# A change to a kernel

A Trainium2 kernel in raw Bass. Each change is traced through the code before it is run; then its result is given, and at the end why.

## The inputs

From the reference program:

~~~python
D_MODEL = 1024
BATCH = 1
SEQ = 256
DEPTH = 2
CONV_WIDTH = D_MODEL // 2
CONV_GROUPS = 8
CONV_K = 3
HEAD_DIM = 64
ATT_WIDTH = D_MODEL - CONV_WIDTH
ATT_HEADS = ATT_WIDTH // HEAD_DIM
IN_WIDTH = 3 * CONV_WIDTH + 3 * ATT_WIDTH
MOBA_BLOCK = 256
MOBA_TOPK = 3
QUERY_CHUNK = 32
ROPE_THETA = 10000.0
N_GROUPS = 4
EXPERTS_PER_GROUP = 4
N_EXPERTS = N_GROUPS * EXPERTS_PER_GROUP
TOP_K_IN_GROUP = 2
D_FF_EXPERT = D_MODEL // 4
EPS = 1e-6
NEG = -1e30
kernel_name = "hymba_conv_moba_hmoe_adaln"
_drawn_inputs = setup_inputs
def setup_inputs(seed: int = 0) -> dict:
    key = jax.random.key(seed)
    ks = jax.random.split(key, 24)
    f32 = jnp.float32
    D, L = D_MODEL, DEPTH
    def nrm(k, shape, s):
        return jax.random.normal(k, shape, f32) * s
    x = jax.random.normal(ks[0], (BATCH, SEQ, D), f32)
    c = jax.random.normal(ks[1], (BATCH, D), f32)
    offset = jax.random.randint(ks[2], (BATCH, 1), 0, 4096, dtype=jnp.int32)
    positions = offset + jnp.arange(SEQ, dtype=jnp.int32)[None, :]
    return {
        "x": x,
        "c": c,
        "positions": positions,
        "norm1_g": 1.0 + nrm(ks[3], (L, D), 0.02),
        "norm2_g": 1.0 + nrm(ks[4], (L, D), 0.02),
        "w_ada": nrm(ks[5], (L, D, 6 * D), 0.5 * D ** -0.5),
        "b_ada": nrm(ks[6], (L, 6 * D), 0.02),
        "w_in": nrm(ks[7], (L, D, IN_WIDTH), D ** -0.5),
        "conv_w": nrm(ks[8], (L, CONV_K, CONV_WIDTH), CONV_K ** -0.5),
        "q_norm_g": 1.0 + nrm(ks[9], (L, HEAD_DIM), 0.02),
        "k_norm_g": 1.0 + nrm(ks[10], (L, HEAD_DIM), 0.02),
        "conv_out_g": 1.0 + nrm(ks[11], (L, CONV_WIDTH), 0.02),
        "attn_out_g": 1.0 + nrm(ks[12], (L, ATT_WIDTH), 0.02),
        "w_out": nrm(ks[13], (L, D, D), D ** -0.5),
        "w_router_group": nrm(ks[14], (L, D, N_GROUPS), D ** -0.5),
        "b_router_group": nrm(ks[15], (L, N_GROUPS), 0.01),
        "w_router_expert": nrm(ks[16], (L, D, N_EXPERTS), D ** -0.5),
        "b_router_expert": nrm(ks[17], (L, N_EXPERTS), 0.01),
        "w_gate": nrm(ks[18], (L, N_EXPERTS, D, D_FF_EXPERT), D ** -0.5),
        "w_up": nrm(ks[19], (L, N_EXPERTS, D, D_FF_EXPERT), D ** -0.5),
        "w_down": nrm(ks[20], (L, N_EXPERTS, D_FF_EXPERT, D), D_FF_EXPERT ** -0.5),
    }
def setup_inputs(seed=0):
    import zlib
    import numpy as np
    out = dict(_drawn_inputs(seed))
    spreads = {}
    factors = {'norm1_g': 4.453,
     'norm2_g': 4.272,
     'q_norm_g': 8.0,
     'k_norm_g': 8.0,
     'conv_out_g': 6.026,
     'attn_out_g': 6.671,
     'b_router_group': 6.695,
     'b_router_expert': 8.0}
    for name, (base, spread) in spreads.items():
        noise = np.random.default_rng([zlib.crc32(name.encode()), seed]).standard_normal(out[name].shape)
        drawn = base * np.exp(spread * noise) if base else spread * noise
        out[name] = __import__('jax').numpy.asarray(drawn.astype(out[name].dtype))
    for name, factor in factors.items():
        out[name] = (out[name] * factor).astype(out[name].dtype)
    return out
~~~

## The kernel

This version passes the check below. Parts that the changes do not touch are left out, as marked.

~~~python
from contextlib import ExitStack
import concourse.bass as bass
import numpy as np
from concourse import mybir
ALU = mybir.AluOpType
ACT = mybir.ActivationFunctionType
AX = mybir.AxisListType
F32 = mybir.dt.float32
F32R = mybir.dt.float32r
I32 = mybir.dt.int32
P = 128
EPS = 1e-6
# ... lines 13 to 16 left out
TWO_PI_B = 0.00193500518798828125
TWO_PI_C = 2 * np.pi - TWO_PI_A - TWO_PI_B
PI_IN = 3.1415925
# ... lines 20 to 25 stand in the diff
def trunk(nc, x, c, positions, norm1_g, norm2_g, w_ada, b_ada, w_in, conv_w, q_norm_g, k_norm_g,
          conv_out_g, attn_out_g, w_out, w_rg, b_rg, w_re, b_re, w_gate, w_up, w_down, out):
    _, S, D = x.shape
    L = norm1_g.shape[0]
    CW = conv_out_g.shape[1]
    AW = attn_out_g.shape[1]
    HD = q_norm_g.shape[1]
    H = AW // HD
    NE, _, F = w_gate.shape[1:]
# ... lines 35 to 37 left out
    T = S // P
    KD = D // P
    KC = CW // P
    HH = HD // 2
    SCALE = float(HD) ** -0.5
    assert (S, D, CW, AW, HD, F, NG, EG) == (256, 1024, 512, 512, 64, 256, 4, 4)
# ... lines 44 to 49 left out
    wout_v = w_out.rearrange("l (s k p) n -> l s p k n", s=2, k=KC)
    ada_v = w_ada.rearrange("l (p k) n -> l p k n", k=KD)
# ... lines 52 to 55 left out
    with ExitStack() as ctx:
        def sb(name, shape, dt=F32):
            return ctx.enter_context(nc.sbuf_tensor(name, shape, dt))
        def sem(name):
            return ctx.enter_context(nc.semaphore(name))
        ps = ctx.enter_context(nc.psum_tensor("ps", [P, 8, 512], F32))
        raw = sb("raw", [P, RAW, 2048])
# ... lines 63 to 67 left out
        act_hi = sb("act_hi", [P, KD, S], F32R)
        act_lo = sb("act_lo", [P, KD, S], F32R)
        tokmaj = sb("tokmaj", [P, T, D])
        qkT = sb("qkT", [P, 2, H // 2, S])
        v_sb = sb("v_sb", [P, T, AW])
        cbc = sb("cbc", [P, 2, KC, S])
        cb, cc = cbc[:, 0, :, :], cbc[:, 1, :, :]
# ... lines 75 to 81 left out
        ones = sb("ones", [P, P])
# ... lines 83 to 86 left out
        c_rep = sb("c_rep", [P, KD, 32])
# ... lines 88 to 102 left out
        before = sb("before", [P, P])
# ... lines 104 to 124 left out
        hg = (qkT[:, :, :, :].rearrange("p w c s -> p (w c) s"),
# ... lines 126 to 134 left out
        r_land = qkT[:, :, :, :].rearrange("p w c s -> p (w c s)")
        rg_in = r_land[:, 0:64].rearrange("p (l h n) -> p l h n", l=L, h=2)
        re_in = r_land[:, 64:320].rearrange("p (l h n) -> p l h n", l=L, h=2)
        stage = qkT[:, :, :, :].rearrange("p w c s -> p (w c s)")
# ... lines 139 to 149 left out
        raw_full = [sem(f"raw_full{r}") for r in range(RAW)]
# ... lines 151 to 157 left out
        lo_done = sem("lo_done")
        unit_used = sem("unit_used")
        const_ready = sem("const_ready")
# ... lines 161 to 166 stand in the diff
        mod_ready = sem("mod_ready")
        sq_done = sem("sq_done")
        rstd_sum = sem("rstd_sum")
# ... lines 170 to 190 left out
        pT_done = sem("pT_done")
        pT_ready = sem("pT_ready")
        pv_done = sem("pv_done")
# ... lines 194 to 199 stand in the diff
        yatt_sum = sem("yatt_sum")
        yatt_root = sem("yatt_root")
        yatt_ready = sem("yatt_ready")
# ... lines 203 to 250 left out
        chunks = [("A0", 0), ("A1", 0)]
        for l in range(L):
            chunks += [("G", l), ("M", l), ("A", l + 1)] if l + 1 < L else [("G1", l), ("M", l), ("G2", l)]
        chunk_of = {q: i for i, q in enumerate(chunks)}
# ... lines 255 to 261 stand in the diff
            return (n + 1) % RING
        stream = [("a", 0, k) for k in range(4)] + [("w", 0, 0), ("w", 0, 1)]
        stream += [("a", 1, 0), ("a", 1, 1), ("w", 0, 2), ("a", 1, 2), ("a", 1, 3)]
        for l in range(L):
            stream += [("w", l, u) for u in range(3 if l == 0 else 2, 11)]
            g, late = chunk_of[("G" if l + 1 < L else "G1", l)], chunk_of[("A", l + 1) if l + 1 < L else ("G2", l)]
            stream += [("a", g, k) for k in range(chunk_units[g])]
            stream += [("w", l, u) for u in range(11, 16)]
            stream += [("a", chunk_of[("M", l)], k) for k in range(KD)]
            stream += [("a", late, k) for k in range(chunk_units[late])]
# ... lines 272 to 282 left out
        ring_slot, landed = {}, {}
        counts, pos = [0] * RAW, 0
        for unit in stream:
            if unit[0] == "x":
                continue
            r = pos % RAW
            counts[r] += 32 if unit[0] == "g" or unit[0] == "a" and unit[1] < 2 else 16
            ring_slot[unit], landed[unit] = r, counts[r]
# ... lines 291 to 295 left out
        def _(sp):
            def load(unit):
                kind, l, i = unit
                r = ring_slot[unit]
                dst = raw[:, r, :]
                if kind == "a":
                    which, layer = chunks[l]
                    row = ada_v[layer, :, i, :]
                    if which in ("A0", "A1"):
                        c0 = 512 * int(which == "A1")
                        for j in range(2):
                            sp.dma_start(dst.rearrange("p (j v n) -> p j v n", j=2, v=2)[:, j, :, :],
                                         ada_v[layer, :, 2 * i + j, 0:2 * D].rearrange("p (v n) -> p v n", v=2)
                                         [:, :, c0:c0 + 512]).then_inc(raw_full[r], 16)
# ... lines 310 to 314 left out
                    elif which == "G":
# ... lines 316 to 319 left out
                    sp.dma_start(dst, src).then_inc(raw_full[r], 16)
                elif kind == "w" and i < 12:
                    blk, half = in_unit(i)
                    step = 2 if unit == ("w", 0, 0) else 4
                    for k0 in range(0, 4, step):
                        sp.dma_start(dst.rearrange("p (k n) -> p k n", k=4)[:, k0:k0 + step, :],
                                     win_v[l, :, 4 * half + k0:4 * half + k0 + step, blk * 512:(blk + 1) * 512]
                                     ).then_inc(w_rest if k0 else raw_full[r], 16)
                elif kind == "w":
                    s, half = (i - 12) // 2, i % 2
                    sp.dma_start(dst.rearrange("p (k n) -> p k n", k=2),
                                 wout_v[l, s, :, 2 * half:2 * half + 2, :]).then_inc(raw_full[r], 16)
                elif kind == "g":
                    e, h = i
                    parts = dst.rearrange("p (g k f) -> p g k f", g=2, k=4)
                    for g, w in enumerate((gate_v, up_v)):
                        sp.dma_start(parts[:, g, :, :], w[l, e, h]).then_inc(raw_full[r], 16)
                else:
                    sp.dma_start(dst.rearrange("p (k n) -> p k n", k=2), down_v[l, i]
# ... lines 339 to 345 stand in the diff
                elif kind == "g":
                    sp.wait_ge(gu_used, 2 * (NP * l + i[0] // 2) + i[1] + 1)
                else:
                    sp.wait_ge(down_used, 2 * (NP * l + i // 2 + 1))
            def extra_loads(l):
                sp.wait_ge(over_known, l + 1)
                with sp.If(sp.value_load(over_i[0:1, l:l + 1], min_val=0, max_val=1) > 0):
                    sp.wait_ge(gu_used, 2 * NP * (l + 1))
                    for e in range(NE):
                        for part in range(3):
                            sp.wait_ge(x_used, 3 * NE * l + 3 * e + part)
                            if part < 2:
                                dst = stage.rearrange("p (g k f) -> p g k f", g=2, k=4)
                                for g, w in enumerate((gate_v, up_v)):
                                    sp.dma_start(dst[:, g, :, :], w[l, e, part]).then_inc(x_full, 16)
                            else:
                                sp.dma_start(stage.rearrange("p (k n) -> p k n", k=2), down_v[l, e]
                                             ).then_inc(x_full, 16)
                with sp.Else():
                    sp.sem_inc(x_full, X_LOADS)
            sp.dma_start(c_col[:, :], c.rearrange("a (p k) -> (a p) k", k=KD)).then_inc(c_landed, 16)
            holder = [None] * RAW
            for unit in stream:
                if unit[0] == "x":
                    extra_loads(unit[1])
                    continue
                r = ring_slot[unit]
                if holder[r] is not None:
                    wait_free(holder[r])
                holder[r] = unit
                load(unit)
            for t in range(T):
                sp.wait_ge(res_ready, T * (L - 1) + t + 1)
                sp.dma_start(out_v[:, t, :], res[:, t, :]).then_inc(out_done, 16)
            sp.wait_ge(out_done, 16 * T)
        @block.gpsimd
        def _(pool):
# ... lines 383 to 389 left out
            pool.memset(ones[:, :], 1.0)
# ... lines 391 to 410 left out
            pool.wait_ge(ada_used, units_before[1])
# ... lines 412 to 426 left out
            for l in range(L - 1):
                pool.wait_ge(mod_sum, steps_before[chunk_of[("G", l)]])
# ... lines 429 to 440 left out
            for g, kind in enumerate(("G1", "G2")):
                pool.wait_ge(mod_sum, steps_before[chunk_of[(kind, L - 1)]])
# ... lines 443 to 453 left out
        def _(act):
# ... lines 455 to 468 left out
            def split_half(l, i):
                n = HALVES * l + i
                unit = ("w", l, i // 2)
                r = ring_slot[unit]
                act.wait_ge(raw_full[r], landed[unit])
                if n == 1:
                    act.wait_ge(w_rest, 16)
                if n >= RING:
                    act.wait_ge(unit_used, n - RING + 1)
                if l > 0 and i < RING and slot(n) < 3:
                    act.wait_ge(scatter_done, (NP + 1) * l)
                elif l > 0 and i == 2:
                    act.wait_ge(scatter_done, (NP + 1) * l - 2)
                act.activation(whi[:, slot(n), :], raw[:, r, (i % 2) * 1024:(i % 2 + 1) * 1024], ACT.Copy
                               ).then_inc(hi_done, 1)
            def split(l, u):
                split_half(l, 2 * u)
                split_half(l, 2 * u + 1)
            def ada_out(kind, l):
                q = chunk_of[(kind, l)]
                act.wait_ge(ada_used, units_before[q + 1])
                if q > 0:
                    act.wait_ge(mod_sum, steps_before[q])
                if kind == "M":
                    act.wait_ge(gate_full, 16 * (l + 1))
                act.activation(mod_rows[:, :], ps[:, 6, :], ACT.Copy).then_inc(mod_evac, 1)
# ... lines 495 to 537 left out
            for l in range(L):
# ... lines 539 to 572 left out
                split(l, 5)
                qk_out(0)
                split(l, 6)
                qk_out(1)
                split(l, 7)
# ... lines 578 to 581 left out
                act.activation(cb, ps[:, 2:4, :].rearrange("p a (b s) -> p (a b) s", s=S),
                               ACT.Copy).then_inc(proj_evac, 1)
                split(l, 8)
                split(l, 9)
                act.wait_ge(unit_used, n0 + 16)
                act.activation(cc, ps[:, 4:6, :].rearrange("p a (b s) -> p (a b) s", s=S),
                               ACT.Copy).then_inc(proj_evac, 1)
                split(l, 10)
                act.wait_ge(rw_ready, 1)
                for w in range(2):
                    act.wait_ge(qkT_done, 2 * l + w + 1)
                    bank = (0, 2)[w]
                    act.activation(qkT[:, w, :, :],
                                   ps[:, bank:bank + 2, :].rearrange("p a (b s) -> p (a b) s", s=S),
# ... lines 596 to 598 left out
                split(l, 11)
                split_half(l, 24)
                pT_out(0)
                pT_out(1)
                split_half(l, 25)
                exps(2)
                exps(3)
                split(l, 13)
                pT_out(2)
                pT_out(3)
                split_half(l, 28)
                act.wait_ge(yconv_ready, l + 1)
                act.activation(cb, cc, ACT.Square).then_inc(csq_ready, 1)
                act.wait_ge(unit_used, n0 + 24)
                act.activation(v_sb[:, :, :], ps[:, 4:6, :], ACT.Copy).then_inc(proj_evac, 1)
                act.wait_ge(csum_done, l + 1)
                act.activation(cb[:, 0, :], ps[:, 7, S:2 * S], ACT.Sqrt, scale=1.0 / CW,
                               bias=eps_col).then_inc(croot, 1)
                split_half(l, 29)
# ... lines 618 to 624 stand in the diff
                    ins = act.activation(hf[:, KC + j, :], ps[:, 4 + j // 2, (j % 2) * S:(j % 2 + 1) * S],
# ... lines 626 to 631 stand in the diff
                               ).then_inc(rstd_sum, 1)
                root(m, 0)
                act.wait_ge(row_added, 4 * l + 3)
# ... lines 635 to 648 left out
                for pair, bank in ((1, 5), (3, 1)):
                    act.wait_ge(xT_done, 4 * m + pair + 1)
                    for j in (2 * pair, 2 * pair + 1):
                        ins = act.activation(hf[:, j, :], ps[:, bank, (j % 2) * S:(j % 2 + 1) * S],
# ... lines 653 to 659 left out
                act.activation(logit4, ps[:, 4, 0:S], ACT.Copy).then_inc(rows_ready, 1)
                if l + 1 < L:
                    ada_out("A", l + 1)
                def piece_out(q, g):
                    act.wait_ge(gather_done, 4 * (NQ * l + q) + g + 1)
                    bank = g if q == 0 else 1
                    for j in range(2):
                        k = 2 * g + j
                        ins = act.activation(hg[q % 2][:, k, :], ps[:, bank, j * S:(j + 1) * S], ACT.Identity,
# ... lines 669 to 732 left out
        def _(dve):
# ... lines 734 to 743 left out
            def split_half(l, i):
                n = HALVES * l + i
                dve.wait_ge(hi_done, n + 1)
                dve.tensor_tensor(wlo[:, slot(n), :],
                                  raw[:, ring_slot[("w", l, i // 2)], (i % 2) * 1024:(i % 2 + 1) * 1024],
                                  whi[:, slot(n), :].bitcast(F32), ALU.subtract).then_inc(lo_done, 1)
            def split(l, u):
                split_half(l, 2 * u)
                split_half(l, 2 * u + 1)
# ... lines 753 to 756 left out
            def token_scale(m, t):
# ... lines 758 to 763 left out
                dve.tensor_scalar(dst, src, stat[:, t:t + 1], None, ALU.mult).then_inc(xn_ready[t], 1)
# ... lines 765 to 795 left out
            dve.tensor_tensor(r_sum[:, :], ident[:, 0:NR], ident[:, 32:32 + NR], ALU.add).then_inc(rsum_ready, 1)
# ... lines 797 to 807 left out
            def first_modulation(a):
                dve.wait_ge(mod_sum, a + 1)
                ks = slice(4 * a, 4 * a + 4)
                dve.tensor_tensor(mod_t[:, 0, :, ks], ps[:, 7, 0:8].rearrange("p (j v) -> p v j", v=2),
                                  mod_col[:, 0, ks, 0:2].rearrange("p j v -> p v j"), ALU.add).then_inc(mod_read, 1)
                dve.wait_ge(mod_read, a + 1)
# ... lines 814 to 816 left out
            def modulation(kind, l):
                h = 0 if kind == "A" else 1
                step = steps_before[chunk_of[(kind, l)]]
                dve.wait_ge(mod_sum, step + 1)
                dve.tensor_tensor(mod_t[:, h, :, :].rearrange("p v (a j) -> p v a j", a=2),
                                  ps[:, 7, 0:16].rearrange("p (j v a) -> p v a j", j=4, v=2),
                                  mod_col[:, h, :, 6 * l + 3 * h:6 * l + 3 * h + 2]
                                  .rearrange("p (a j) v -> p v a j", a=2), ALU.add).then_inc(mod_read, 1)
                dve.wait_ge(mod_read, step + 1)
                dve.scalar_tensor_tensor(out=mod_t[:, h, 1, :], in0=mod_t[:, h, 1, :], scalar=1.0,
                                         in1=mod_col[:, h, :, (6 + h) * L + l], op0=ALU.add, op1=ALU.mult
                                         ).then_inc(mod_ready, 1)
            def gate_row(kind, l):
                q = chunk_of[(kind, l)]
                width = 512 if kind == "G" else 256
                dve.wait_ge(ada_used, units_before[q + 1])
                dve.wait_ge(gate_bias, 32 * (L - 1) + 16 * (gates_before[q] - L + 2) if kind != "G" else 32 * (l + 1))
# ... lines 834 to 852 left out
            for l in range(L):
# ... lines 854 to 874 left out
                def head_squares(w):
# ... lines 876 to 880 left out
                    dve.tensor_reduce(stat[:, 4:36].rearrange("p (t w h) -> p w t h", t=T, w=2)[:, w, :, :],
                                      squares.rearrange("p (t h d) -> p t h d", t=T, d=HD),
                                      AX.X, ALU.add).then_inc(qk_sum, 1)
# ... lines 884 to 889 left out
                for t in range(T):
# ... lines 891 to 904 left out
                    ins = dve.tensor_tensor(q4[:, :, 1, :], xc[:, :, 1, :], xs[:, :, 0, :], ALU.add)
                    ins.then_inc(rope_done, 1)
                    dve.wait_ge(rope_done, T * l + t + 1)
                    split(l, 8 + t)
                split(l, 10)
                def softmax_max(u):
# ... lines 911 to 913 left out
                    link(dve.scalar_tensor_tensor(out=rows, in0=ps[:, b0:b0 + 2, 0:384], scalar=SCALE,
                                                  in1=mask[:, :].unsqueeze(1).to_broadcast([P, 2, 384]),
                                                  op0=ALU.mult, op1=ALU.add))
# ... lines 917 to 921 left out
                def heads_out(a):
                    dve.wait_ge(pv_done, 2 * l + a + 1)
                    dve.tensor_tensor(
# ... lines 925 to 927 left out
                        .to_broadcast([P, T, 4, HD]), ALU.mult).then_inc(yatt_raw, 1)
# ... lines 929 to 931 left out
                split(l, 11)
                dve.wait_ge(proj_evac, 5 * l + 4)
                dve.wait_ge(unit_used, n0 + 20)
                dve.tensor_tensor(cg[:, :, 2:S + 2], cc,
                                  ps[:, 4:6, :].rearrange("p a (b s) -> p (a b) s", s=S), ALU.mult
                                  ).then_inc(gated_done, 1)
                split(l, 12)
# ... lines 939 to 941 left out
                for j in range(KC):
                    taps = [mix_col[:, j, 2 * L + 3 * l + k:2 * L + 3 * l + k + 1] for k in range(3)]
                    link(dve.tensor_scalar(cc[:, j, :], cg[:, j, 0:S], taps[0], None, ALU.mult))
                    for k in (1, 2):
# ... lines 946 to 952 stand in the diff
                dve.wait_ge(croot, l + 1)
                link(dve.reciprocal(cb[:, 1, :], cb[:, 0, :]))
                for j in range(KC):
                    ins = dve.scalar_tensor_tensor(out=cc[:, j, :], in0=cc[:, j, :],
                                                   scalar=mix_col[:, j, l:l + 1], in1=cb[:, 1, :],
                                                   op0=ALU.mult, op1=ALU.mult)
                link(ins)
                link(dve.tensor_copy(act_hi[:, 0:KC, :], cc))
                dve.tensor_tensor(act_lo[:, 0:KC, :], cc, act_hi[:, 0:KC, :].bitcast(F32),
# ... lines 962 to 965 left out
                for t in range(T):
                    ins = dve.tensor_tensor_reduce(out=tokmaj[:, t, AW:2 * AW], in0=tokmaj[:, t, 0:AW],
                                                   in1=tokmaj[:, t, 0:AW], scale=1.0, scalar=0.0,
                                                   op0=ALU.mult, op1=ALU.add, accum_out=stat[:, t:t + 1])
                ins.then_inc(yatt_sum, 1)
                split_half(l, 29)
                dve.wait_ge(yatt_root, l + 1)
                link(dve.reciprocal(stat[:, 0:2], stat[:, 2:4]))
                for t in range(T):
# ... lines 975 to 987 stand in the diff
                    dve.tensor_tensor(res[:, t, cols], res[:, t, cols], tokmaj[:, t, cols], ALU.add
                                      ).then_inc(row_added, 1)
                m = 2 * l + 1
                dve.wait_ge(gate_full, 16 * (l + 1))
                dve.wait_ge(row_done, 2 * l + 1)
                residual(0, 0)
                residual(0, 1)
                dve.wait_ge(row_done, 2 * l + 2)
# ... lines 996 to 1001 stand in the diff
                link(square_sum(1, slice(512, D), stat[:, 61:62]))
                dve.wait_ge(sq_done, l + 1)
                dve.tensor_tensor(stat[:, 1:2], stat[:, 60:61], stat[:, 61:62], ALU.add).then_inc(rstd_sum, 1)
# ... lines 1005 to 1007 left out
                dve.tensor_scalar(tokmaj[:, 1, 0:512].rearrange("p (k q) -> p q k", k=4),
                                  res[:, 1, 0:512].rearrange("p (q k) -> p q k", k=4),
                                  stat[:, 1:2], None, ALU.mult).then_inc(xn_ready[1], 1)
                dve.wait_ge(mod_ready, m + 2)
                for pair, bank in ((0, 4), (2, 0)):
                    dve.wait_ge(xT_done, 4 * m + pair + 1)
                    for j in (2 * pair, 2 * pair + 1):
                        ins = dve.tensor_scalar(hf[:, j, :], ps[:, bank, (j % 2) * S:(j % 2 + 1) * S],
                                                mod_t[:, 1, 1, j:j + 1], mod_t[:, 1, 0, j:j + 1],
                                                ALU.mult, ALU.add)
# ... lines 1018 to 1028 left out
                link(dve.tensor_tensor(lg[:, :, :], ps[:, 5, 0:64].rearrange("p (t n) -> p t n", t=T)[:, :, 0:NR],
                                       r_b[:, l, :].unsqueeze(1).to_broadcast([P, T, NR]), ALU.add))
# ... lines 1031 to 1035 left out
                link(dve.tensor_tensor(tie, tie,
                                       tri[:, :, :].unsqueeze(1).to_broadcast([P, T * (NG + 1), EG, EG]),
                                       ALU.mult))
                link(dve.tensor_tensor(beat, beat, tie, ALU.add))
                link(dve.tensor_reduce(rnk[:, :, :].rearrange("p t n -> p (t n)")
                                       .rearrange("p (g e) -> p g e", e=EG), beat, AX.X, ALU.add))
# ... lines 1042 to 1044 left out
                dve.scalar_tensor_tensor(out=asg[:, :, :].rearrange("p t (g e) -> p t g e", e=EG),
                                         in0=rank_e, scalar=2.0, in1=in_group, op0=ALU.is_lt, op1=ALU.mult
# ... lines 1047 to 1135 left out
                with dve.If(dve.value_load(over_i[0:1, l:l + 1], min_val=0, max_val=1) > 0):
# ... lines 1137 to 1140 left out
                    x_link(dve.tensor_tensor(pick[:, 0, :, :], pick[:, 0, :, :], combine[:, :, :], ALU.mult))
                    for e in range(NE):
                        dve.wait_ge(x_sil, NE * l + e + 1)
                        for t in range(T):
                            ins = dve.scalar_tensor_tensor(out=hid[:, t, :], in0=ps[:, t, F:2 * F],
                                                           scalar=pick[:, 0, t, e:e + 1], in1=sil[:, t, :],
                                                           op0=ALU.mult, op1=ALU.mult)
                        ins.then_inc(x_hid, 1)
                    dve.wait_ge(x_used, 3 * NE * (l + 1))
                    for t in range(T):
                        x_link(dve.tensor_tensor(y_f.rearrange("p (a b) -> p a b", a=2), ps[:, 4 + 2 * t:6 + 2 * t, :],
                                                 gates[:, 1, :].rearrange("p (a b) -> p a b", a=2), ALU.mult))
                        dve.tensor_tensor(res[:, t, :], res[:, t, :], y_f, ALU.add).then_inc(x_added, 1)
# ... lines 1154 to 1163 left out
        def _(pe):
            def ada_acc(kind, l, ks):
                q = chunk_of[(kind, l)]
                if ks[0] == 0 and q > 0:
                    pe.wait_ge(mod_evac, steps_before[q])
                    if gates_before[q]:
                        pe.wait_ge(gate_row_ready, gates_before[q])
                for k in ks:
                    unit = ("a", q, k)
                    pe.wait_ge(raw_full[ring_slot[unit]], landed[unit])
                    if kind in ("G1", "G2"):
                        for j in range(2):
                            for i in range(4):
                                c0 = j * D + 256 * i
                                ins = pe.matmul(ps[32 * i:32 * i + 32, 6, 0:256], c_rep[:, 2 * k + j, :],
                                                raw[:, ring_slot[unit], c0:c0 + 256],
                                                start=(k == 0 and j == 0), stop=(k == 3 and j == 1),
                                                skip_group_check=True)
                        ins.then_inc(ada_used, 1)
                        continue
                    for i in range(4):
# ... lines 1185 to 1192 stand in the diff
                    pe.wait_ge(mod_read, a)
                for j in range(4):
                    ins = pe.matmul(ps[:, 7, 2 * j:2 * j + 2], mod_rows[:, j * P:(j + 1) * P], rowsel2[:, :],
                                    start=True, stop=True)
                ins.then_inc(mod_sum, 1)
            def ada_cols(kind, l):
                q = chunk_of[(kind, l)]
                pe.wait_ge(mod_evac, steps_before[q] + 1)
                if steps_before[q] > 0:
                    pe.wait_ge(mod_read, steps_before[q])
                for j in range(4):
                    rows = mod_rows[:, j * P:(j + 1) * P] if kind == "A" else mod_rows[:, j::4]
                    ins = pe.matmul(ps[:, 7, 4 * j:4 * j + 4], rows, rowsel[:, :], start=True, stop=True)
                ins.then_inc(mod_sum, 1)
            def spin(bank, n):
                for _ in range(n):
                    pe.matmul(ps[:, bank, 0:P], ident[:, :], ones[:, :], start=True, stop=True)
            def long_spin(bank, n):
                for _ in range(n):
                    pe.matmul(ps[:, bank, 0:384], ident[:, :], mask[:, :], start=True, stop=True)
            def first_transposes(banks):
                for t in range(T):
                    pe.wait_ge(xn_ready[t], 1)
                    for bank in banks:
                        for j in (2 * bank, 2 * bank + 1):
                            ins = pe.transpose(ps[:, bank, (j % 2) * S + t * P:(j % 2) * S + (t + 1) * P],
                                               tokmaj[:, t, j * P:(j + 1) * P], ident[:, :])
                        if t == T - 1:
                            ins.then_inc(xT_done, 1)
# ... lines 1222 to 1227 stand in the diff
                        if m % 2 and t == T - 1 and pair == 2:
                            pe.wait_ge(xn_upper, m // 2 + 1)
                        for j in (2 * pair, 2 * pair + 1):
                            ins = pe.transpose(ps[:, bank, (j % 2) * S + t * P:(j % 2) * S + (t + 1) * P],
# ... lines 1232 to 1243 left out
            ada_acc("A0", 0, range(0, 1))
            pe.wait_ge(lines_in, 16 * NLINES)
            for h in range(2):
                for k in range(KD):
                    rows = mod_lines[:, k * P:(k + 1) * P] if h == 0 else mod_lines[:, (k // 4) * 512 + k % 4:
                                                                                  (k // 4 + 1) * 512:4]
                    c0 = 8 * L * (KD * h + k)
                    pe.transpose(ps[:, 4, c0:c0 + 8 * L], rows, ident[0:8 * L, 0:8 * L])
            for j in range(KC):
                c0 = 16 * L * KD + 5 * L * j
# ... lines 1254 to 1256 left out
            ada_acc("A0", 0, range(1, 3))
            first_transposes((0, 1))
            ada_acc("A0", 0, range(3, 4))
# ... lines 1260 to 1262 left out
            for l in range(L):
# ... lines 1264 to 1287 left out
                for u in range(6):
# ... lines 1289 to 1293 left out
                    for half in range(2):
                        if i == 0:
                            pe.wait_ge(act_ready, 4 * l + 2 * part + half + 1)
# ... lines 1297 to 1342 left out
                for half in range(4):
                    in_half(12 + half, 4, 2 * half, True)
                gate_kind = "G" if l + 1 < L else "G1"
                half_units = chunk_units[chunk_of[(gate_kind, l)]] // 2
                ada_acc(gate_kind, l, range(0, half_units))
# ... lines 1348 to 1350 left out
                ada_acc(gate_kind, l, range(half_units, 2 * half_units))
# ... lines 1352 to 1355 left out
                for half in range(3):
                    in_half(16 + half, 4, 2 * half, True)
# ... lines 1358 to 1365 left out
                for half in range(3):
                    in_half(20 + half, 4, 2 * half, False)
                probs_T(2)
# ... lines 1369 to 1383 stand in the diff
                    for p, (pa, pw) in enumerate(PASSES):
                        for n in ns:
                            ins = pe.matmul(ps[:, 2 * t + n, :], acts[pa][:, k, t * P:(t + 1) * P],
                                            w[pw][:, n * 512:(n + 1) * 512], start=(k == 0 and p == 0),
                                            stop=(k == KD - 1 and p == 2))
                    return ins
                pe.wait_ge(ymc_ready, l + 1)
                pe.wait_ge(yatt_raw, 2 * (l + 1))
                for half in range(4):
# ... lines 1393 to 1400 stand in the diff
                                a0 = (j % 2) * S + t * P
                                ins = pe.transpose(ps[:, 4 + j // 2, a0:a0 + P], tokmaj[:, t, j * P:(j + 1) * P],
                                                   ident[:, :])
                        ins.then_inc(yT_done, 1)
                pe.wait_ge(yma_ready, l + 1)
# ... lines 1406 to 1414 stand in the diff
                if l + 1 < L:
                    ada_acc("A", l + 1, range(0, 4))
                else:
                    ada_acc("G2", l, range(0, 2))
                transposes(m, (4, 5, 0, 1))
                if l + 1 < L:
                    ada_acc("A", l + 1, range(4, 6))
                pe.wait_ge(rw_ready, 1)
                for k in range(KD):
# ... lines 1424 to 1429 left out
                    ins = pe.matmul(ps[i:i + 32, 4, 0:S], r_w[:, l, k, :], hf[:, k, :], start=(k < 4),
                                    stop=(k >= 4), skip_group_check=True)
# ... lines 1432 to 1439 left out
                if l + 1 < L:
                    ada_acc("A", l + 1, range(6, 8))
                    spin(7, 2)
                else:
                    ada_acc("G2", l, range(2, 4))
                    spin(7, 2)
                pe.wait_ge(asg_ready, l + 1)
                pe.matmul(ps[:, 5, 0:T * NE], before[:, :], asg[:, :, :].rearrange("p t e -> p (t e)"), start=True,
                          stop=False, skip_group_check=True)
                pe.matmul(ps[:, 5, NE:2 * NE], ones[:, :], asg[:, 0, :], start=False, stop=True,
                          skip_group_check=True).then_inc(place_done, 1)
                for t in range(T):
                    ins = pe.matmul(ps[:, 4, 64:64 + NE], ones[:, :], asg[:, t, :], start=(t == 0),
                                    stop=(t == T - 1))
                ins.then_inc(count_done, 1)
                if l + 1 < L:
                    ada_cols("A", l + 1)
# ... lines 1457 to 1469 left out
                def gate_up(p, h):
# ... lines 1471 to 1474 left out
                    for i in range(2):
                        unit = ("g", l, (2 * p + i, h))
                        pe.wait_ge(raw_full[ring_slot[unit]], landed[unit])
                        ws.append(raw[:, ring_slot[unit], :].rearrange("p (g k f) -> p g k f", g=2, k=4))
                    for kk in range(4):
# ... lines 1480 to 1482 left out
                        for i in range(2):
                            c0 = (p % 2) * P + i * SLOTS
                            ins = pe.matmul(ps[i * SLOTS:(i + 1) * SLOTS, 0, :], hg[p // 2 % 2][:, k, c0:c0 + SLOTS],
                                            ws[i][:, :, kk, :], start=(k == 0), stop=(k == KD - 1),
                                            skip_group_check=True)
# ... lines 1488 to 1494 left out
                def down(p):
# ... lines 1496 to 1498 left out
                    for i in range(2):
                        unit = ("d", l, 2 * p + i)
                        pe.wait_ge(raw_full[ring_slot[unit]], landed[unit])
# ... lines 1502 to 1579 left out
                with pe.If(pe.value_load(over_i[0:1, l:l + 1], min_val=0, max_val=1) > 0):
# ... lines 1581 to 1588 left out
                    for e in range(NE):
                        loads = X_LOADS * l + 16 * 5 * e
                        for half in range(2):
                            pe.wait_ge(x_full, loads + 32 * (half + 1))
# ... lines 1593 to 1621 left out
def kernel(**inputs):
# ... lines 1623 to 1626 left out
    for name in _INS:
        a = np.ascontiguousarray(inputs[name])
        arrays[f"in_{name}_dram"] = a
        args.append(nc.dram_tensor(f"in_{name}_dram", a.shape, mybir.dt.from_np(a.dtype),
                                   kind="ExternalInput").ap())
# ... lines 1632 to 1636 left out
~~~

## The check

Each version is built for the chip and then run in the instruction-level simulator with its race detector on. The run must end, and the outputs must be finite and agree with the reference within bounds. A version can fail by a data race, a semaphore race, a deadlock, NaN or inf, wrong values, a read of memory that it has not written, or a refusal by the build. The simulator fills memory that was never written with NaN and refuses most reads of bytes that still belong to an earlier tile.

## Change 1, to the kernel above

~~~diff
--- before.py
+++ after.py
@@ -20,6 +20,7 @@
 BIG = 4096.0
 RING = 6
 RAW = 10
+SUM_FROM = 4
 SLOTS = 64
 PAIR_BANK = (0, 2, 0, 2)
 PASSES = ((0, 0), (0, 1), (1, 0))
@@ -161,6 +162,7 @@
         rowsel_ready = sem("rowsel_ready")
         crep_ready = sem("crep_ready")
         ada_used = sem("ada_used")
+        acc_used = sem("acc_used")
         mod_evac = sem("mod_evac")
         mod_sum = sem("mod_sum")
         mod_read = sem("mod_read")
@@ -194,6 +196,7 @@
         yconv_ready = sem("yconv_ready")
         csq_ready = sem("csq_ready")
         csum_done = sem("csum_done")
+        csq_added = sem("csq_added")
         croot = sem("croot")
         ymc_ready = sem("ymc_ready")
         yatt_raw = sem("yatt_raw")
@@ -255,7 +258,10 @@
         steps_before = [sum(1 for kind, _ in chunks[:i] if kind[0] != "G") for i in range(len(chunks))]
         gates_before = [sum(1 for kind, _ in chunks[:i] if kind[0] == "G") for i in range(len(chunks))]
         chunk_units = [4 if kind in ("A0", "A1", "G1", "G2") else KD for kind, _ in chunks]
-        units_before = [sum(chunk_units[:i]) for i in range(len(chunks) + 1)]
+        pe_steps = [SUM_FROM + 1 if kind == "M" else n for (kind, _), n in zip(chunks, chunk_units)]
+        units_before = [sum(pe_steps[:i]) for i in range(len(chunks) + 1)]
+        sum_units = KD - SUM_FROM
+        acc = qkT[:, :, :, :].rearrange("p w c s -> p (w c s)")
         def in_unit(u):
             return (IN_ORDER[u % 3], u // 3) if u < 6 else (IN_ORDER[u // 2], u % 2)
         def slot(n):
@@ -339,7 +345,9 @@
                                  ).then_inc(raw_full[r], 16)
             def wait_free(unit):
                 kind, l, i = unit
-                if kind == "a":
+                if kind == "a" and chunks[l][0] == "M" and i >= SUM_FROM:
+                    sp.wait_ge(acc_used, sum_units * chunks[l][1] + i - SUM_FROM + 1)
+                elif kind == "a":
                     sp.wait_ge(ada_used, units_before[l] + i + 1)
                 elif kind == "w":
                     sp.wait_ge(lo_done, HALVES * l + 2 * i + 2)
@@ -618,7 +626,6 @@
                 act.wait_ge(yatt_sum, l + 1)
                 act.activation(stat[:, 2:4], stat[:, 0:2], ACT.Sqrt, scale=1.0 / AW,
                                bias=eps_col).then_inc(yatt_root, 1)
-                ada_out("M", l)
                 split_half(l, 30)
                 act.wait_ge(yT_done, l + 1)
                 for j in range(KC):
@@ -626,6 +633,7 @@
                                          ACT.Copy, scale=mix_col[:, j, L + l:L + l + 1])
                 ins.then_inc(yf_ready, 1)
                 split_half(l, 31)
+                ada_out("M", l)
                 m = 2 * l + 1
                 act.wait_ge(row_added, 4 * l + 2)
                 act.activation(tokmaj[:, 0, :], res[:, 0, :], ACT.Square, accum_out=stat[:, 0:1]
@@ -946,7 +954,12 @@
                         link(dve.scalar_tensor_tensor(out=cc[:, j, :], in0=cg[:, j, k:k + S], scalar=taps[k],
                                                       in1=cc[:, j, :], op0=ALU.mult, op1=ALU.add))
                 dve.tensor_tensor(cc, cc, cb, ALU.mult).then_inc(yconv_ready, 1)
-                split(l, 13)
+                split_half(l, 26)
+                dve.wait_ge(csq_ready, l + 1)
+                dve.tensor_tensor(cb[:, 0:2, :], cb[:, 0:2, :], cb[:, 2:4, :], ALU.add).then_inc(csq_added, 1)
+                dve.wait_ge(csq_added, 2 * l + 1)
+                dve.tensor_tensor(cb[:, 0, :], cb[:, 0, :], cb[:, 1, :], ALU.add).then_inc(csq_added, 1)
+                split_half(l, 27)
                 split_half(l, 28)
                 dve.wait_ge(exp_done, 4 * (l + 1))
                 link(dve.reciprocal(stat[:, 20:36], stat[:, 20:36]))
@@ -975,13 +988,26 @@
                     ins = dve.tensor_scalar(tokmaj[:, t, 0:AW], tokmaj[:, t, 0:AW], stat[:, t:t + 1], None,
                                             ALU.mult)
                 ins.then_inc(yatt_ready, 1)
+                def add_units(ks):
+                    for k in ks:
+                        unit = ("a", chunk_of[("M", l)], k)
+                        r = ring_slot[unit]
+                        dve.wait_ge(raw_full[r], landed[unit])
+                        if k == SUM_FROM:
+                            ins = dve.tensor_scalar(acc, raw[:, r, :], c_rep[:, k, 0:1], None, ALU.mult)
+                        else:
+                            dve.wait_ge(acc_used, sum_units * l + k - SUM_FROM)
+                            ins = dve.scalar_tensor_tensor(out=acc, in0=raw[:, r, :], scalar=c_rep[:, k, 0:1],
+                                                           in1=acc, op0=ALU.mult, op1=ALU.add)
+                        ins.then_inc(acc_used, 1)
+                add_units((4, 5))
                 split_half(l, 30)
-                modulation("M", l)
                 dve.wait_ge(yf_ready, l + 1)
                 link(dve.tensor_copy(act_hi[:, KC:KD, :], hf[:, KC:KD, :]))
                 dve.tensor_tensor(act_lo[:, KC:KD, :], hf[:, KC:KD, :], act_hi[:, KC:KD, :].bitcast(F32),
                                   ALU.subtract).then_inc(yma_ready, 1)
                 split_half(l, 31)
+                add_units((6, 7))
                 def residual(t, n):
                     cols = slice(n * 512, (n + 1) * 512)
                     link(dve.tensor_tensor(tokmaj[:, t, cols], ps[:, 2 * t + n, :], gates[:, 0, cols], ALU.mult))
@@ -996,6 +1022,7 @@
                 residual(1, 0)
                 dve.wait_ge(rstd_root, T * m + 1)
                 dve.reciprocal(stat[:, 0:1], stat[:, 2:3]).then_inc(rstd_ready, 1)
+                modulation("M", l)
                 dve.wait_ge(unit_used, n0 + 32)
                 residual(1, 1)
                 dve.wait_ge(row_added, 4 * l + 4)
@@ -1185,8 +1212,15 @@
                         row = 2 * k + i // 2 if q < 2 else k
                         ins = pe.matmul(ps[32 * i:32 * i + 32, 6, :], c_rep[:, row, :],
                                         raw[:, ring_slot[unit], i * 512:(i + 1) * 512],
-                                        start=(k == 0), stop=(k == chunk_units[q] - 1), skip_group_check=True)
+                                        start=(k == 0), stop=(kind != "M" and k == chunk_units[q] - 1),
+                                        skip_group_check=True)
                     ins.then_inc(ada_used, 1)
+            def ada_sum(l):
+                pe.wait_ge(acc_used, sum_units * (l + 1))
+                for i in range(4):
+                    ins = pe.matmul(ps[32 * i:32 * i + 32, 6, :], ones[:, 0:32], acc[:, i * 512:(i + 1) * 512],
+                                    start=False, stop=True, skip_group_check=True)
+                ins.then_inc(ada_used, 1)
             def first_cols(a):
                 pe.wait_ge(mod_evac, a + 1)
                 if a > 0:
@@ -1222,6 +1256,7 @@
             def transposes(m, banks=(0, 1, 2, 3)):
                 for t in range(T):
                     if m == 2 * L - 1 and t > 0:
+                        pe.wait_ge(mod_read, steps_before[chunk_of[("M", L - 1)]] + 1)
                         spin(7, 4)
                     pe.wait_ge(xn_ready[t], m + 1)
                     for pair, bank in enumerate(banks):
@@ -1369,15 +1404,13 @@
                 probs_T(3)
                 in_half(23, 4, 6, False)
                 ada_acc("M", l, range(0, 2))
-                pe.wait_ge(csq_ready, l + 1)
-                for j in range(KC):
-                    ins = pe.matmul(ps[:, 7, S:2 * S], ones[:, :], cb[:, j, :], start=(j == 0), stop=(j == KC - 1))
-                ins.then_inc(csum_done, 1)
+                pe.wait_ge(csq_added, 2 * (l + 1))
+                pe.matmul(ps[:, 7, S:2 * S], ones[:, :], cb[:, 0, :], start=True, stop=True).then_inc(csum_done, 1)
                 pe.wait_ge(pT_ready, 4 * (l + 1))
                 pe.wait_ge(proj_evac, 5 * (l + 1))
                 values(0)
                 values(1)
-                ada_acc("M", l, range(2, 8))
+                ada_acc("M", l, range(2, SUM_FROM))
                 def out_half(s, half, t, ns):
                     w = wait_half(l, 24 + 4 * s + half)
                     k = 4 * s + half
@@ -1393,8 +1426,7 @@
                     for t in range(T):
                         ins = out_half(0, half, t, (0, 1))
                     ins.then_inc(unit_used, 1)
-                    if half == 0:
-                        ada_cols("M", l)
+                    if half == 1:
                         pe.wait_ge(yatt_ready, l + 1)
                         for j in range(KC):
                             for t in range(T):
@@ -1406,9 +1438,11 @@
                 for half in range(4):
                     ins = out_half(1, half, 0, (0, 1))
                 ins.then_inc(row_done, 1)
+                ada_sum(l)
                 for half in range(4):
                     ins = out_half(1, half, 1, (0,))
                 ins.then_inc(row_done, 1)
+                ada_cols("M", l)
                 for half in range(4):
                     out_half(1, half, 1, (1,)).then_inc(unit_used, 1)
                 m = 2 * l + 1
~~~

### Trace

**Step 1. The hunks in order.**
- `SUM_FROM = 4`; new semaphores `acc_used`, `csq_added`.
- `pe_steps` makes an "M" chunk count 5 in `units_before`; `sum_units` = 4; `acc` is a [P, 2048] view of `qkT`.
- SP `wait_free`: M units 4..7 are freed by `acc_used`.
- ACT: `ada_out("M", l)` moves behind `split_half(l, 31)`.
- DVE: the squares in `cb` are folded to `cb[:, 0, :]` between halves 26 and 27.
- DVE: `add_units((4, 5))` and `add_units((6, 7))` enter; `modulation("M", l)` moves behind `rstd_ready`.
- PE: M's `stop` goes; `ada_sum` adds to bank 6 from `acc`.
- PE: a `mod_read` wait before `spin(7, 4)`.
- PE: one csum matmul in bank 7; `ada_acc("M")` ends at k = 3.
- PE: y transposes move to half 1; `ada_sum` follows the first `row_done`, `ada_cols("M")` the second.

**Step 2. Counts.** The chunks are A0, A1, G0, M0, A(1), G1, M1, G2, with steps 4, 4, 8, 5, 8, 4, 5, 4. So `units_before` is 0, 4, 8, 16, 21, 29, 33, 38, 42. In M0 the PE increments `ada_used` at k = 0..3 (17..20) and once in `ada_sum` (21). ACT's `ada_out("M", 0)` waits for `units_before[4]` = 21. A(1)'s first unit is 22, as `units_before[4] + 0 + 1` says. The printed waits agree.

**Step 3. `acc_used`.** Layer 0: k = 4 takes it to 1; k = 5 waits for 1, gives 2; k = 6 waits for 2; k = 7 waits for 3, gives 4. Layer 1 runs 5..8. SP waits for `4 * layer + i - 3`, so M4 is freed at 1 or 5 and M7 at 4 or 8. `ada_sum` waits for 4, then 8. Each in-place update of `acc` is behind a self-wait, which the Trainium skill's VectorE page asks of a same-engine read after write.

**Step 4. Does the sum have the right value?** For M, q is 3 or 6, so the old code used `row = k`, with `c_rep[:, k, :]` as weights against `raw[:, r, i*512:...]`. DVE multiplies by `c_rep[:, k, 0:1]`. If the 32 columns are copies, as the name and the shape `[P, KD, 32]` indicate, `ones[:, 0:32]` against `acc` gives the same partition sum in all 32 rows. The writer of `c_rep` is left out; PE used it earlier, and DVE has since waited on PE's `mod_sum`. Both DVE instructions have fp32 SBUF operands starting at partition 0.

**Step 5. Does bank 6 keep its partial sum?** k = 0 starts each of four quadrants, and k = 1..3 add. The PSUM page says a non-starting matmul adds where the bits are set. Between k = 3 and `ada_sum`, PE runs `out_half` into banks 0..3 and transposes into 4 and 5. Nothing writes or starts in bank 6. ACT reads it only after `ada_used` 21 or 38. The next chunk's first matmul there waits for `mod_evac`, which M's evacuation supplies.

**Step 6. Is `qkT` free when `acc` is written?** Its score readers precede the softmax. DVE has passed `exp_done >= 4 * (l + 1)` and `pv_done` before `add_units`. Router landing bytes were consumed before `rw_ready`, on which ACT waits before filling `qkT`. The next writers are `hg` (ACT after `gather_done`, presumably a PE increment in later program order than `ada_sum`) and `stage` (after `gu_used`). PE matmuls complete in order, so `ada_sum` has read `acc` by then. Any further alias in lines 126 to 134 is not visible.

**Step 7. Can the raw ring stall?** RAW is 10. Layer 0 streams G0..G7, w11..w15, M0..M7. M4 takes G7's slot, M5 w11's (`lo_done` 24), M6 w12's (26), M7 w13's (28). DVE has done halves 26 and 27 before any `add_units`. Layer 1 has four G1 units: M0 takes w10's slot, M1..M4 take G1's, M5..M7 the same w's. A(1) units 0 and 1 need w14 and w15, which do not hold up M.

**Step 8. The fold of the squares.** ACT reaches `csq_ready` after halves 26, 27, 28 and `pT_out(3)`. Half 28 needs `unit_used >= 23`, so half 22, whose low part DVE made in `split(l, 11)`. Thus DVE waiting between 26 and 27 closes no loop. `csq_added` goes 1, 2, then 3, 4; the self-wait 2l + 1 orders the adds and PE waits for 2(l + 1). Summing four planes first equals the old four-matmul accumulation. ACT overwrites `cb[:, 0, :]` only after `csum_done`; DVE's reciprocal into `cb[:, 1, :]` is later still, behind `croot`.

**Step 9. The out projection, by hand, layer 0.** PE uses half 24 (`unit_used` 25), then half 25 (26), then waits for `yatt_ready`. To give it, DVE needs halves 28 and 29; ACT's half 29 needs only `unit_used` 24. ACT's half 30 needs 25, given. DVE then runs units 4 and 5, and half 30. PE's transposes give `yT_done`; ACT gives `yf_ready`; its half 31 needs 26, given. DVE gives `yma_ready`, half 31, units 6 and 7. PE finishes t = 0 and meets `ada_sum`. ACT's `ada_out` now has its count and stands before `row_added`, so `ada_cols` gets `mod_evac`. DVE's residual 0 needs `row_done` 1, already given. No cycle appears.

**Step 10. Does the later modulation meet a bank 7 write?** DVE reads `ps[:, 7, 0:16]` after `mod_sum` 3 (layer 0) or 5. Could `spin(7, ...)` collide? In layer 1, `transposes(3)` spins before `xn_ready[1]`; the new wait is `mod_read >= 4 + 1`, which that read itself raises. In layer 0 there is no spin there; `spin(7, 2)` comes after `xn_ready[1]`, which DVE issues behind its own `mod_read` wait. `ada_cols` comes after csum was evacuated, since ACT's sqrt preceded the `ada_out` it waits for.

**Step 11. Who reads `mod_t` and is it in time?** DVE's own use waits for `mod_ready, m + 2`. ACT's use waits for `xT_done`, which needs both `xn_ready` semaphores, and the second follows `modulation` on DVE; ACT's own `mod_ready` wait would be in left-out lines. `mod_t[:, 1]` of the earlier layer was long consumed. `residual(1, 1)` waits for `unit_used` 32, which PE gives after `ada_cols`, whose inputs need nothing from DVE past unit 7.

**Step 12. Weighing.** No fault was found. The riskiest new accesses are `acc` on top of `qkT`, closed by `dve.wait_ge(exp_done, 4 * (l + 1))` with the `pv_done` waits, and the late bank 7 read, closed by the new `pe.wait_ge(mod_read, ...)`. What remains is unseen aliases and ACT's unseen `mod_ready` wait. The forecast is that this version will pass.

Verdict before the run: it passes the check (chance of passing: 88 in 100).

### Result

The version passed the check.

## Why change 1 passed

A near version failed with a data race:

~~~text
PsumBankConflict: PSUM bank conflict (core 0): PE WRITE(ps) and the earlier DVE READ(ps) both use PSUM bank 7, partitions 0-31, and nothing orders them: the earlier instruction is DVE instruction #394 and engine PE is only synchronized with DVE instructions through #393.
Prior Instruction I-2582 : DVE TensorTensor wait:S[mod_sum]>=5 out=[dt.float32@mod_t_set+16:[[32, 128], [1, 16]]] in=[dt.float32@ps_set+3584:[[4096, 128], [1, 4], [4, 4]], dt.float32@mod_col_set+137:[[256, 128], [1, 2], [16, 8]]] op=AluOpType.add  update:S[mod_read]++1
[cut]
~~~

From that version to this one:

~~~diff
--- before.py
+++ after.py
@@ -1257,4 +1257,5 @@
                 for t in range(T):
                     if m == 2 * L - 1 and t > 0:
+                        pe.wait_ge(mod_read, steps_before[chunk_of[("M", L - 1)]] + 1)
                         spin(7, 4)
                     pe.wait_ge(xn_ready[t], m + 1)
~~~

The easiest place to break was PSUM bank 7 in the last layer. The change moves `modulation("M", l)` on DVE to after `rstd_ready`, so its read `ps[:, 7, 0:16]` now comes late. In that layer `transposes(m, (4, 5, 0, 1))` runs `spin(7, 4)` before `pe.wait_ge(xn_ready[t], m + 1)` at t = 1, and `spin` writes bank 7. The `xn_ready[1]` wait, whose increment DVE issues after the modulation, therefore stands too late on PE to protect the read.

The near version lacks only `pe.wait_ge(mod_read, steps_before[chunk_of[("M", L - 1)]] + 1)`. Its message names a PE write and a DVE TensorTensor read of bank 7. The read waits for `mod_sum` 5, starts at `ps_set+3584` (7 × 512) and raises `mod_read`. Four non-gate chunks come before M1, so the added wait is for `mod_read` 5, the increment this very read makes.

The deciding rule is in the message and the Trainium skill's PSUM page: two engines on one bank and quadrant must be ordered. The wait closes no loop in the printed lines: the modulation needs `mod_sum`, which `ada_cols` gives earlier on PE, and `rstd_root`, which ACT gives from row 0. Layer 0 has no spin at that place.

The trace in hindsight. The forecast was right. Step 10 decided it: it asked whether the later read meets a bank 7 write, and gave `mod_read >= 4 + 1` as the order for the spin that stands before `xn_ready[1]`. The near run confirms that without that wait nothing orders this read before a PE write of bank 7.

Step 4 took the 32 columns of `c_rep` as copies from its name and shape, step 6 used "presumably" for `gather_done` and left aliases unseen, and step 11 left ACT's `mod_ready` wait to left-out lines. For the simulator, the pass settles these doubts as far as its schedule and race detector reach; whether a chip agrees was not run.

To carry over. When a read of a PSUM bank is moved later on one engine, list every later filler matmul into that bank and check that a wait that covers the read (on its own increment, or on one that its engine issues on a later compute instruction) stands before each, and not merely after it.
